# A change to a kernel

A Trainium2 kernel in raw Bass. Each change is traced through the code before it is run; then its result is given, and at the end why.

## The inputs

From the reference program:

~~~python
D_MODEL = 1024
BATCH = 1
SEQ = 128
DEPTH = 2
DEC_BATCH = 1
DEC_SEQ = 256
PAST_LEN = 128
GRID_W = 64
N_EVEN = (DEPTH + 1) // 2
N_ODD = DEPTH // 2
NORM_EPS = 1e-6
ROPE_BASE = 10000.0
HA = 4
DKA = 128
DVA = 128
GLA_CHUNK = 16
HB = 4
DKB = 128
DVB = 128
MLSTM_CHUNK = 64
HQ_C = 8
HKV_C = 2
G_C = HQ_C // HKV_C
HD_C = 64
WINDOW = 128
BAND_BLOCK = 128
H_D = 8
D_CQ = 384
D_C = 256
NOPE = 64
ROPE = 32
VD = 64
Q_BLOCK = 128
D_FF = -(-8 * D_MODEL // (3 * 256)) * 256
MIX_EVEN = HA * DVA + HB * DVB
MIX_ODD = HQ_C * HD_C + H_D * VD
EVEN_SPLITS = (HA * DKA, HA * DKA, HA * DKA, HA * DVA, HA * DVA, HB * DKB, HB * DKB, HB * DVB, HB * DVB, 4 * HB)
ODD_SPLITS = (HQ_C * HD_C, HKV_C * HD_C, HKV_C * HD_C, D_CQ, D_C, ROPE)
P_EVEN = sum(EVEN_SPLITS)
P_ODD = sum(ODD_SPLITS)
F32 = jnp.float32
kernel_name = 'hybrid_diffusion_prefix_trunk_step'
~~~

The reference program's inputs, by name, type and shape:

~~~text
x_prompt: float32 [1, 128, 1024]
x_sample: float32 [1, 256, 1024]
state_hgrn: float32 [1, 1, 2, 4, 128, 128]
state_mlstm_c: float32 [1, 1, 2, 4, 128, 128]
state_mlstm_n: float32 [1, 1, 2, 4, 128]
state_mlstm_m: float32 [1, 1, 2, 4]
cache_swa_k: float32 [1, 1, 128, 2, 64]
cache_swa_v: float32 [1, 1, 128, 2, 64]
cache_mla_ckv: float32 [1, 1, 128, 256]
cache_mla_krope: float32 [1, 1, 128, 32]
c: float32 [1, 1024]
c_ctx: float32 [1024]
w_in_even: float32 [1, 1024, 4624]
hgrn_lower_bounds: float32 [2, 2, 512]
hgrn_norm_g: float32 [1, 128]
mlstm_gate_bias: float32 [1, 4, 4]
mlstm_norm_g: float32 [1, 128]
w_out_even: float32 [1, 1024, 1024]
w_in_odd: float32 [1, 1024, 1440]
swa_sink: float32 [1, 8]
mla_q_norm_g: float32 [1, 384]
mla_w_uq: float32 [1, 384, 768]
mla_kv_norm_g: float32 [1, 256]
mla_w_uk: float32 [1, 256, 512]
mla_w_uv: float32 [1, 256, 512]
w_out_odd: float32 [1, 1024, 1024]
ada_w: float32 [2, 1024, 6144]
ada_b: float32 [2, 6144]
norm1_g: float32 [2, 1024]
norm2_g: float32 [2, 1024]
ffn_w1: float32 [2, 1024, 2816]
ffn_w3: float32 [2, 1024, 2816]
ffn_w2: float32 [2, 2816, 1024]
final_norm_g: float32 [1024]
~~~

## The kernel

This version passes the check below. Parts that the changes do not touch are left out, as marked.

~~~python
from contextlib import ExitStack
import numpy as np
import concourse.bass as bass
from concourse import mybir
F32 = mybir.dt.float32
F32R = mybir.dt.float32r
I32 = mybir.dt.int32
ALU = mybir.AluOpType
ACT = mybir.ActivationFunctionType
AX = mybir.AxisListType
P = 128
D = 1024
DT = D // P
# ... lines 14 to 18 left out
FF = 2816
FT = FF // P
# ... lines 21 to 27 left out
PR = 3
# ... lines 29 to 32 left out
for _name, _k in (("c", 8), ("c_ctx", 8), ("norm1_g", 16), ("norm2_g", 16), ("final_norm_g", 8),
                  ("hgrn_lower_bounds", 16), ("hgrn_norm_g", 1), ("mlstm_norm_g", 1),
                  ("mla_q_norm_g", 3), ("mla_kv_norm_g", 2), ("state_mlstm_n", 8)):
    ROWS[_name] = (_n, _k)
    _n += _k
# ... lines 38 to 44 stand in the diff
NCONST = _n
for _name, _k in (("swa_cos", 256), ("swa_sin", 256), ("mla_cos", 256), ("mla_sin", 256), ("swa_turn", 128),
# ... lines 47 to 50 left out
def shape_constants():
    out = np.zeros((P, NALL), np.float32)
    def put(name, value):
        a, k = CONSTS[name]
# ... lines 55 to 61 stand in the diff
        ax, half = d // 2, d // 4
        inv = (10000.0 ** (-np.arange(0, ax, 2, dtype=np.float32) / ax)).astype(np.float32)
        cos, sin = np.zeros((d, TL), np.float32), np.zeros((d, TL), np.float32)
        turn = np.zeros((d, d), np.float32)
        for a, at in ((0, rows), (1, cols)):
# ... lines 67 to 85 left out
    put("band1", np.where(t < s, -BIG, 0).astype(np.float32))
    rep = np.zeros((P, P), np.float32)
# ... lines 88 to 100 stand in the diff
            return range(at, at + n)
        at += n
    raise KeyError(place)
# ... lines 104 to 122 stand in the diff
    ada("norm1")
    add("up0", FT - 2, DT, 256, 2)
    add("down0", 16, 11, 128)
    add("in1", 2, DT, 256)
# ... lines 127 to 139 stand in the diff
    units = plan_units()
    RAW, SPLIT = 3, 2
    number = {(n, i): u for u, (n, i, _, _) in enumerate(units)}
    native = [n.startswith("ada") for n, _, _, _ in units]
    split_units = [u for u in range(len(units)) if not native[u]]
    split_index = {u: s for s, u in enumerate(split_units)}
    native_index = {u: s for s, u in enumerate(u for u in range(len(units)) if native[u])}
    ctx = ExitStack()
    with ctx:
        def sb(name, shape, dt=F32):
            return ctx.enter_context(nc.sbuf_tensor(name, shape, dt))
        def sem(name):
            return ctx.enter_context(nc.semaphore(name))
        X = sb("X", [P, DT, T])
        h_hi = sb("h_hi", [P, DT, T], F32R)
        h_lo = sb("h_lo", [P, DT, T], F32R)
        raw = [sb(f"raw{i}", [P, 2048]) for i in range(RAW)]
        w_hi = [sb(f"w_hi{i}", [P, 2048], F32R) for i in range(SPLIT)]
        w_lo = [sb(f"w_lo{i}", [P, 2048], F32R) for i in range(SPLIT)]
        const = sb("const", [P, NCONST])
# ... lines 160 to 166 stand in the diff
        oml = sb("oml", [P, 8])
        bound_exp = sb("bound_exp", [P, 3, 8])
# ... lines 169 to 189 left out
        PF, SI = PFSI[:, 0], PFSI[:, 1]
# ... lines 191 to 200 left out
        u_hi, u_lo, sa, uf, vada_raw = overlay([
            ("u_hi", [P, FT, T], F32R), ("u_lo", [P, FT, T], F32R), ("sa", [P, 2, T], F32), ("uf", [P, 2, T], F32),
            ("vada_raw", [P, 2, 2048], F32)])
# ... lines 204 to 207 left out
        def cst(name):
            a, k = CONSTS[name]
            return const[:, a:a + k] if a < NCONST else const_odd[:, a - NCONST:a - NCONST + k]
        ident, ones = cst("ident"), cst("ones")
# ... lines 212 to 249 left out
            def fill(self, pe, key):
                m = self.at[key] = len(self.at)
                if m >= self.n:
                    pe.wait_ge(self.free[m % self.n], m // self.n)
                return self.places[self.banks[m % self.n]]
            def filled(self, eng, key):
                eng.wait_ge(self.done, self.at[key] + 1)
                return self.places[self.banks[self.at[key] % self.n]]
            def read(self, key):
                return self.free[self.at[key] % self.n]
            def was_read(self, eng, key):
                eng.wait_ge(self.read(key), self.at[key] // self.n + 1)
        dense = Ring("dense", [0, 1, 2])
        adas = Ring("ada", [3, 4])
# ... lines 264 to 269 left out
        S = {}
# ... lines 271 to 288 left out
        release = {}
        raw_need, seen = [], [0] * RAW
        pieces = {u: (2 if n.startswith("up") else 6 if n == "uq" else 3 if n == "out1" else 4 if n == "in1" and i < 2 else 1)
                  for u, (n, i, _, _) in enumerate(units)}
        for u in range(len(units)):
            seen[u % RAW] += 16 * pieces[u]
# ... lines 295 to 301 stand in the diff
        def mix_part(h, tile):
# ... lines 303 to 307 left out
        marks = {}
        def mark(mm, key):
            marks[key] = len(marks) + 1
            mm.then_inc(S["half_used"], 1)
# ... lines 312 to 318 left out
        def sides(ap, w):
# ... lines 320 to 332 stand in the diff
            def three(out, terms, first=True, last=True):
                for j, (s_hi, s_lo, m_hi, m_lo) in enumerate(terms):
                    pe.matmul(out, s_hi, m_hi, start=first and j == 0, stop=False)
# ... lines 336 to 353 stand in the diff
                        if k == DT - 1:
                            mm.then_inc(dense.done, 1)
                release[u] = (dense.done, dense.at[keys[1]] + 1)
# ... lines 357 to 369 stand in the diff
                if last:
                    mm.then_inc(dense.done, 1)
                    release[u] = (dense.done, dense.at[key] + 1)
                return bk
            def turn(ring, key, parts):
                bk = ring.fill(pe, key)
                for at, src in parts:
# ... lines 377 to 425 stand in the diff
                    pe.wait_ge(S["sq_ready"], 2 * n + i + 1)
                    mm = pe.matmul(out[:, 0:T], ones, sq[:, i, :], start=i == 0, stop=i == 1)
                mm.then_inc(misc.done, 1)
# ... lines 429 to 435 left out
            def ffn(l, ready):
                first_features([("gate", l, 0), ("up", l, 0)], number[(f"up{l}", 0)], ready)
                for f in range(1, FT):
                    u = number[(f"up{l}", f)]
# ... lines 440 to 456 stand in the diff
                            mm = three(out, [(*weight(u, 11, k, 0), u_hi[:, f, :], u_lo[:, f, :])],
# ... lines 458 to 461 left out
                    mm.then_inc(dense.done, 1)
                    release[u] = (dense.done, dense.at[("down", l, m)] + 1)
                    if l == 1 and m:
                        turn_y(m - 1)
# ... lines 466 to 479 stand in the diff
                    turn(dense, ("x", c, g), [(j * P, xtok[:, c, (4 * g + j) * P:(4 * g + j + 1) * P])
# ... lines 481 to 484 left out
            turn(misc, "ada_b", [(0, ada_rows[:, :])])
# ... lines 486 to 495 stand in the diff
                features(("in0", j), *in0(j * P))
            def level(i):
                pe.wait_ge(S["level_ready"], i + 1)
                for c in range(NCH):
# ... lines 500 to 505 left out
                    mm.then_inc(misc.done, 1)
# ... lines 507 to 539 left out
            def hgrn_end(j):
# ... lines 541 to 554 left out
                elif j == 17:
                    for c in range(NCH):
                        misc.was_read(pe, ("level", len(LEVELS) - 1, c))
                    for c in range(NCH):
# ... lines 559 to 563 left out
                        for h in range(H):
# ... lines 565 to 570 left out
                            for a, (s, m) in enumerate(terms):
                                mm = pe.matmul(o, s, m, start=h == 0 and a == 0,
# ... lines 573 to 580 stand in the diff
                else:
# ... lines 582 to 608 left out
            def inner(j):
# ... lines 610 to 616 left out
                mm.then_inc(mix.done, 1)
# ... lines 618 to 625 left out
            pe.wait_ge(S["n0_in"], 1)
# ... lines 627 to 633 stand in the diff
                if j % 2 and j < 2 * H - 1:
# ... lines 635 to 643 stand in the diff
            pe.transpose(out[0:8, 0:P], C_new[:, :, P], ident).then_inc(mix.done, 1)
            turn_head(2 * H - 1)
# ... lines 646 to 687 left out
            pe.matmul(out[:, 0:T], cst("rep")[96:128, :], krr[96:128, :], start=True, stop=True).then_inc(misc.done, 1)
            misc.was_read(pe, ("rep",))
            rotate(("rot", 5), turn_m, kr4[:, P:T])
# ... lines 691 to 696 stand in the diff
                for j in range(2):
# ... lines 698 to 716 left out
            def scores(n, job):
# ... lines 718 to 724 stand in the diff
# ... lines 725 to 766 left out
            def values(n, job):
                kind, part, pairs, t, k0, nk = job
                turned_in.was_read(pe, ("pT", n))
                first, last = ends[n]
                if first:
                    pv_bank[0] = pvs.fill(pe, ("pv", job_tile[n]))
                for i, j in enumerate(pairs):
                    at = i * P if part == "ctx" else (t - 1) * P
                    for k in range(nk // P):
                        chunk = k0 // P + k
                        for x in range(2):
                            v = (vt[:, chunk, 64 * x:64 * x + 64] if kind == "swa"
                                 else vm[:, chunk, (2 * j + x) * 64:(2 * j + x) * 64 + 64])
                            mm = pe.matmul(pv_bank[0][64 * x:64 * x + 64, at:at + P], v,
                                           pT[:, n % 2, 384 * x + i * nk + k * P:384 * x + i * nk + (k + 1) * P],
                                           start=k == 0 and at == 0, stop=k == nk // P - 1, skip_group_check=True)
                if last:
                    mm.then_inc(pvs.done, 1)
                else:
                    mark(mm, ("pv", n))
            pv_bank = [None]
            pe_own = [0]
            for n in range(len(jobs) + VALUE_LAG):
# ... lines 790 to 793 left out
                if n >= VALUE_LAG:
                    values(n - VALUE_LAG, jobs[n - VALUE_LAG])
# ... lines 796 to 802 stand in the diff
# ... lines 803 to 807 left out
            mm.then_inc(misc.done, 1)
        @block.sync
        def _(sp):
            w = {"in0": I["w_in_even"][0], "in1": I["w_in_odd"][0], "out0": I["w_out_even"][0],
# ... lines 812 to 818 stand in the diff
                    sp.dma_start(xtok[:, 0, :], I["x_prompt"][0]).then_inc(S["x_in"], 16)
                    sp.dma_start(xtok[:, 1:3, :], I["x_sample"][0].rearrange("(c p) d -> p c d", p=P))\
                        .then_inc(S["x_in"], 16)
                if u >= RAW:
                    last = u - RAW
# ... lines 824 to 830 stand in the diff
                    pieces_of = [(dst[:, :, 0:P], k_first(I["ffn_w1"][l])[:, :, i * P:(i + 1) * P]),
                                 (dst[:, :, P:2 * P], k_first(I["ffn_w3"][l])[:, :, i * P:(i + 1) * P])]
# ... lines 833 to 838 stand in the diff
                    src = k_first(w["in1"])[:, :, 0:512].rearrange("p k (g j e) -> p k g j e", g=2, j=4)
                    to = dst.rearrange("p k (j g e) -> p k g j e", j=2, g=2)
                    pieces_of = [(to[:, :, g, j], src[:, :, g, 2 * i + j]) for g in range(2) for j in range(2)]
                elif name == "out1":
                    cols = slice(i * 256, i * 256 + 256)
                    swa = w["out1"][0:512, cols].rearrange("(x j e) n -> e x j n", x=2, j=4)
                    pieces_of = [(dst[64 * x:64 * x + 64, 0:4, :], swa[:, x]) for x in range(2)]
# ... lines 846 to 861 left out
        def _(pool):
# ... lines 863 to 871 left out
            for s, u in enumerate(split_units):
# ... lines 873 to 876 left out
                for at in range(0, n, 512):
# ... lines 878 to 884 stand in the diff
            split_at = [0]
            def step(ins):
                own[0] += 1
                ins.then_inc(S["act_own"], 1)
# ... lines 889 to 910 left out
            def norm(n, base):
                act.preload_act_table_set("natural_log_exp_and_others")
                bk = misc.filled(act, ("stat", n))
                act.activation(rstd[:, 0, :], bk[:, 0:T], ACT.Ln, bias=eps_col[:, :], scale=1.0 / D)\
                    .then_inc(misc.read(("stat", n)), 1)
                misc.was_read(act, ("stat", n))
                act.activation(rstd[:, 0, :], rstd[:, 0, :], ACT.Exp, scale=-0.5).then_inc(S["rstd_ready"], 1)
                if n < 4:
                    l, k = n // 2, 3 * (n % 2)
                    for m in range(DT):
                        act.wait_ge(S["ht_ready"], base + m + 1)
                        for c, a, b in ((1, 0, TC), (0, TC, T)):
                            ins = act.activation(h_hi[:, m, a:b], ht[:, m % 2, a:b], ACT.Identity,
                                                 bias=mod[:, l, 8 * k + m, c:c + 1])
                        ins.then_inc(S["hhi_ready"], 1)
            def out_projection(l, n):
                for m in range(DT):
                    ahead(f"out{l}", m // 2, end_of(f"up{l}", FT))
                split_to(split_index[number[(f"up{l}", 0)]] + SPLIT)
# ... lines 930 to 943 stand in the diff
                for f in range(FT):
# ... lines 945 to 950 left out
                    act.activation(sa[:, f % 2, :], bk[:, 0:T], ACT.Silu).then_inc(dense.read(("gate", l, f)), 1)
# ... lines 952 to 980 left out
            act.dma_start(row_in[:, 0:8], I["swa_sink"]).then_inc(S["small_in"], 16)
# ... lines 982 to 989 left out
            norm(0, 0)
# ... lines 991 to 997 stand in the diff
                h = j % 4
                dst, f = ((q, ACT.Silu), (PF, ACT.Sigmoid), (SI, ACT.Sigmoid))[j // 4]
                act.activation(dst[:, h, :], bk[:, 0:T], f).then_inc(dense.read(("in0", j)), 1)
# ... lines 1001 to 1126 left out
            cache = [(cin_k[:], I["cache_swa_k"].rearrange("b n t h e -> (b n t) (h e)")),
# ... lines 1128 to 1134 stand in the diff
            norm(2, 24)
            end = end_of("uv", 2)
# ... lines 1137 to 1254 left out
        def _(dve):
# ... lines 1256 to 1258 left out
            def step(ins):
                own[0] += 1
                ins.then_inc(S["dve_own"], 1)
                dve.wait_ge(S["dve_own"], own[0])
            biases_made = [0]
# ... lines 1264 to 1283 stand in the diff
                g = vec[:, ROWS[f"norm{n % 2 + 1}_g"][0] + 8 * l:][:, 0:8]
                step(dve.tensor_tensor(gain[:, n], gain[:, n], g.unsqueeze(2).to_broadcast([P, 8, 2]), ALU.mult))
            def norm(n, base, place):
                l, k = n // 2, 3 * (n % 2)
                def low(m):
                    dve.wait_ge(S["hhi_ready"], base + m + 1)
                    for c, a, b in ((1, 0, TC), (0, TC, T)):
                        ins = dve.scalar_tensor_tensor(h_lo[:, m, a:b], ht[:, m % 2, a:b], mod[:, l, 8 * k + m, c:c + 1],
                                                       h_hi[:, m, a:b].bitcast(F32), ALU.add, ALU.subtract)
                    ins.then_inc(S["h_ready"], 1)
                dve.wait_ge(S["rstd_ready"], n + 1)
                for m in range(DT):
                    if m >= 2:
                        dve.wait_ge(S["h_ready"], base + m - 1)
                    for c, a, b in ((1, 0, TC), (0, TC, T)):
                        ins = dve.scalar_tensor_tensor(ht[:, m % 2, a:b], X[:, m, a:b], gain[:, n, m, c:c + 1],
                                                       rstd[:, 0, a:b], ALU.mult, ALU.mult)
# ... lines 1301 to 1308 stand in the diff
                    step(dve.tensor_tensor(sq[:, 0, :], X[:, 0, :], X[:, 0, :], ALU.mult))
                elif m < DT - 1:
                    step(dve.tensor_tensor(sq[:, 1, :], X[:, m, :], X[:, m, :], ALU.mult))
                    ins = dve.tensor_tensor(sq[:, 0, :], sq[:, 0, :], sq[:, 1, :], ALU.add)
                    if m < DT - 2:
                        step(ins)
                    else:
                        ins.then_inc(S["sq_ready"], 1)
# ... lines 1317 to 1335 left out
            def ffn(l):
                def low_u(f):
                    dve.wait_ge(S["uhi_ready"], FT * l + f + 1)
                    dve.tensor_tensor(u_lo[:, f, :], uf[:, f % 2, :], u_hi[:, f, :].bitcast(F32), ALU.subtract)\
                        .then_inc(S["u_ready"], 1)
                for f in range(FT):
                    dense.was_read(dve, ("gate", l, f))
                    bk = dense.filled(dve, ("up", l, f))
                    if f >= 2:
                        dve.wait_ge(S["u_ready"], FT * l + f - 1)
                    dve.tensor_tensor(uf[:, f % 2, :], sa[:, f % 2, :], bk[:, 0:T], ALU.mult)\
                        .then_inc(dense.read(("up", l, f)), 1)
# ... lines 1348 to 1360 stand in the diff
                for m in range(DT):
# ... lines 1362 to 1376 stand in the diff
                    dve.tensor_copy(X[:, 4 * g:4 * g + 4, c * P:(c + 1) * P],
                                    bk[:, :].rearrange("p (j t) -> p j t", j=4)).then_inc(dense.read(("x", c, g)), 1)
            bk = misc.filled(dve, "vec")
            dve.tensor_copy(vec[:, :], bk[:, 0:NROWS]).then_inc(misc.read("vec"), 1)
            bk = misc.filled(dve, "ada_b")
            dve.tensor_copy(ada_b_col[:, :], bk[:, 0:96]).then_inc(misc.read("ada_b"), 1)
            bk = misc.filled(dve, "rowb")
# ... lines 1384 to 1395 stand in the diff
# ... lines 1396 to 1509 left out
            for d in range(2):
                bk = misc.filled(dve, ("kv", 2 + d))
                for h in range(H):
# ... lines 1513 to 1519 stand in the diff
            m0 = rowb[:, 24:32].rearrange("p (d h) -> p d h", d=2).unsqueeze(1).to_broadcast([P, NCH, 2, H])
            dve.tensor_tensor(ss, m0, mc, ALU.subtract).then_inc(S["m_cols"], 1)
            dve.wait_ge(S["m_cols"], 2)
            dve.engine_nop().then_inc(dense.read("m_cols"), 1)
            for c in range(NCH):
                bk = misc.filled(dve, ("hg_o", c))
                dve.tensor_copy(o_hg[:, c], bk[:, :].rearrange("p (h v) -> p h v", h=H))\
                    .then_inc(misc.read(("hg_o", c)), 1)
# ... lines 1528 to 1581 left out
            def head_low(i):
# ... lines 1583 to 1585 left out
                dve.scalar_tensor_tensor(h_lo[:, i, :], bk[:, 0:T], g, h_hi[:, i, :].bitcast(F32), ALU.mult, ALU.subtract)\
                    .then_inc(mix.read(("head", i)), 1)
                mix.was_read(dve, ("head", i))
                dve.engine_nop().then_inc(S["h_ready"], 1)
            def sum_head(h):
                dve.wait_ge(S["ml_sq"], h + 1)
# ... lines 1592 to 1598 stand in the diff
                if j < 2 * H - 1:
                    weights(j + 1)
# ... lines 1601 to 1607 stand in the diff
                        scale_head(h)
# ... lines 1609 to 1611 left out
                for i in TURN_HEADS.get(j, ()):
# ... lines 1613 to 1618 stand in the diff
            head_low(2 * H - 1)
# ... lines 1620 to 1623 left out
            dve.wait_ge(S["s_out"], 16)
# ... lines 1625 to 1631 stand in the diff
                kind = "swa" if i < 5 else "mla"
# ... lines 1633 to 1636 left out
                dve.tensor_tensor(rt[:, 1, :], bk[:, 0:TL], cst(kind + "_sin"), ALU.mult)\
                    .then_inc(misc.read(("rot", i)), 1)
# ... lines 1639 to 1651 left out
            for k in range(5):
# ... lines 1653 to 1656 left out
                else:
# ... lines 1658 to 1663 stand in the diff
                              ckv_hi[:, :, T:TK].bitcast(F32), ALU.subtract).then_inc(misc.read(("cache",)), 1)
            rope(6)
            rope(7)
            for n in range(len(jobs) + VALUE_LAG):
                if n < len(jobs):
                    kind, part, pairs, t, k0, nk = jobs[n]
# ... lines 1670 to 1684 left out
                if 1 <= n <= len(jobs):
# ... lines 1686 to 1692 left out
                    for x in range(2):
                        for i in range(np_):
                            c = x * np_ + i
                            p = pr[:, (n - 1) % PR, 384 * x + i * nk:384 * x + (i + 1) * nk]
                            ins = dve.tensor_scalar(p, p, s_[:, 4, c:c + 1], None, ALU.mult)
                    ins.then_inc(S["p_ready"], 1)
                if n >= VALUE_LAG and ends[n - VALUE_LAG][1]:
# ... lines 1700 to 1702 left out
                    dve.tensor_tensor(mix_part(h_lo, tile), mix_bank(bk, tile), mix_part(h_hi, tile).bitcast(F32),
                                      ALU.subtract).then_inc(pvs.read(("pv", tile)), 1)
# ... lines 1705 to 1711 stand in the diff
            dve.wait_ge(S["y_rstd_ready"], 1)
# ... lines 1713 to 1724 left out
def kernel(**inputs):
# ... lines 1726 to 1728 left out
    arrays, I, O = {}, {}, []
# ... lines 1730 to 1732 left out
        I[name] = nc.dram_tensor(f"in_{name}", a.shape, mybir.dt.from_np(a.dtype), kind="ExternalInput").ap()
    for i, shape in enumerate(_OUTS):
        O.append(nc.dram_tensor(f"out_{i}", shape, F32, kind="ExternalOutput").ap())
# ... lines 1736 to 1738 left out
~~~

## The check

Each version is built for the chip and then run in the instruction-level simulator with its race detector on. The run must end, and the outputs must be finite and agree with the reference within bounds. A version can fail by a data race, a semaphore race, a deadlock, NaN or inf, wrong values, a read of memory that it has not written, or a refusal by the build. The simulator fills memory that was never written with NaN and refuses most reads of bytes that still belong to an earlier tile.

## Change 1, to the kernel above

~~~diff
--- before.py
+++ after.py
@@ -38,7 +38,7 @@
 NROWS = _n
 CONSTS = {}
 _n = 0
-for _name, _k in (("ident", 128), ("ones", 128), ("strips", 2), ("levels", 8 * 128),
+for _name, _k in (("ident", 128), ("ones", 128), ("levels", 8 * 128),
                   ("tri_f", 128), ("tri_b", 128), ("big_f", 128), ("big_b", 128)):
     CONSTS[_name] = (_n, _k)
     _n += _k
@@ -55,7 +55,6 @@
         out[:value.shape[0], a:a + k] = value.reshape(value.shape[0], k)
     put("ident", np.eye(P, dtype=np.float32))
     put("ones", np.ones((P, P), np.float32))
-    put("strips", np.tile(np.eye(32, 2, dtype=np.float32), (4, 1)))
     pos = np.arange(TL)
     rows, cols = (pos // 64).astype(np.float32), (pos % 64).astype(np.float32)
     for name, d, n in (("swa", 64, 2), ("mla", 32, 4)):
@@ -88,13 +87,12 @@
     rep[96:] = np.tile(np.eye(32, dtype=np.float32), (1, 4))
     put("rep", rep)
     return out
-ADA_PLACES = {"start": 4, "norm0": 1, "hgrn_norm": 1, "mlstm": 4, "mlstm_norm": 1, "norm1": 1, "ffn0": 10,
-              "norm2": 1, "norm3": 1}
-assert sum(ADA_PLACES.values()) == 24
-VADA, VADA_UP = 2 * ADA_PLACES["ffn0"], 12
+ADA_PLACES = {"start": 8, "levels": 4, "mlstm": 8, "mlstm_norm": 2, "norm1": 2, "ffn0": 20, "norm2": 2, "cq": 2}
+assert sum(ADA_PLACES.values()) == 48
+VADA, VADA_UP = ADA_PLACES["ffn0"], 12
 VADA_AT_UP = {3 + 3 * n // 2: n for n in range(VADA_UP)}
 VADA_AT_DOWN = {n: VADA_UP + n for n in range(VADA - VADA_UP)}
-def ada_pairs(place):
+def ada_units(place):
     at = 0
     for name, n in ADA_PLACES.items():
         if name == place:
@@ -104,19 +102,20 @@
 def plan_units():
     units = []
     add = lambda name, n, kt, cols, first=0: units.extend((name, first + i, kt, cols) for i in range(n))
-    def ada(place, pairs=None):
-        units.extend((f"ada{p // 12}", 2 * (p % 12) + i, DT, 256)
-                     for p in (ada_pairs(place) if pairs is None else pairs) for i in range(2))
-    ada("start", range(0, 3))
+    def ada(place, first=0, end=None):
+        units.extend((f"ada{n // 24}", n % 24, 2, 1024) for n in ada_units(place)[first:end])
+    ada("start", 0, 6)
     add("in0", 1, DT, 256)
-    ada("start", range(3, 4))
+    ada("start", 6)
     add("in0", 6, DT, 256, 1)
     add("gates", 1, DT, 16)
-    add("in0", 9, DT, 256, 7)
-    ada("norm0")
-    add("in0", 2, DT, 256, 16)
+    add("in0", 2, DT, 256, 7)
+    for i in range(4):
+        ada("levels", i, i + 1)
+        add("in0", 1, DT, 256, 9 + i)
+    add("in0", 5, DT, 256, 13)
     add("out0", 2, DT, 256)
-    for place in ("hgrn_norm", "mlstm", "mlstm_norm"):
+    for place in ("mlstm", "mlstm_norm"):
         ada(place)
     add("out0", 2, DT, 256, 2)
     add("up0", 2, DT, 256)
@@ -127,13 +126,12 @@
     ada("norm2")
     add("in1", 3, DT, 256, 2)
     add("in1", 1, DT, 160, 5)
+    ada("cq")
     add("uq", 2, 3, 384)
     add("uk", 2, 2, 256)
     add("uv", 2, 2, 256)
     add("out1", 4, DT, 256)
-    add("up1", 2, DT, 256)
-    ada("norm3")
-    add("up1", FT - 2, DT, 256, 2)
+    add("up1", FT, DT, 256)
     add("down1", 16, 11, 128)
     return units
 def build(nc, I, O):
@@ -160,7 +158,7 @@
         vec = sb("vec", [P, NROWS])
         ada_b_col = sb("ada_b_col", [P, 96])
         cond = sb("cond", [P, DT, 32])
-        ada_row = sb("ada_row", [P, 2, 512])
+        ada_row = sb("ada_row", [P, 2, 256])
         mod = sb("mod", [P, 2, 48, 2])
         gain = sb("gain", [P, 4, DT, 2])
         lb = sb("lb", [P, 8])
@@ -295,7 +293,7 @@
             raw_need.append(seen[u % RAW])
         vada_in = [sem("vada_in0"), sem("vada_in1")]
         raw_in = [S["raw_in0"], S["raw_in1"], S["raw_in2"]]
-        first_vada = ada_pairs("ffn0")[0]
+        first_vada = ada_units("ffn0")[0] // 4
         fetch_at = {("up", f - 1): n for f, n in VADA_AT_UP.items()}
         fetch_at.update({("down", m - 1) if m else ("up", FT - 1): n for m, n in VADA_AT_DOWN.items()})
         block = ctx.enter_context(nc.Block())
@@ -320,13 +318,13 @@
             return ap.rearrange("p (x n) -> p x n", x=2)[:, :, 0:w]
         def sinks(ap, pairs):
             return ap.rearrange("p (x j) -> p x j", x=2)[:, :, pairs[0]:pairs[-1] + 1]
-        vada_at_up = {3 * q + 5: q for q in range(VADA_UP // 2)}
-        vada_at_down = {min(2 * q + 2, DT - 1): VADA_UP // 2 + q for q in range((VADA - VADA_UP) // 2)}
+        vada_at_up = {f + 1: n // 4 for f, n in VADA_AT_UP.items() if n % 4 == 3}
+        vada_at_down = {min(m + 1, DT - 1): n // 4 for m, n in VADA_AT_DOWN.items() if n % 4 == 3}
+        lo_need = [0]
+        for u in split_units:
+            lo_need.append(lo_need[-1] + (units[u][2] * units[u][3] + 511) // 512)
         @block.tensor
         def _(pe):
-            def raw_unit(u):
-                pe.wait_ge(raw_in[u % RAW], raw_need[u])
-                return raw[u % RAW][:, 0:2048].rearrange("p (k n) -> p k n", k=DT)
             def weight(u, kt, k, c, n=P):
                 at = units[u][3] * k + c
                 return w_hi[split_index[u] % SPLIT][:, at:at + n], w_lo[split_index[u] % SPLIT][:, at:at + n]
@@ -336,18 +334,24 @@
                     pe.matmul(out, s_hi, m_lo, start=False, stop=False)
                     mm = pe.matmul(out, s_lo, m_hi, start=False, stop=last and j == len(terms) - 1)
                 return mm
-            def unit_ready(u):
-                pe.wait_ge(S["lo_ready"], split_index[u] + 1)
+            lo_seen = [0]
+            def unit_ready(u, k=None):
+                s, n = split_index[u], units[u][3]
+                need = lo_need[s + 1] if k is None else lo_need[s] + (n * (k + 1) + 511) // 512
+                if need > lo_seen[0]:
+                    pe.wait_ge(S["lo_ready"], need)
+                    lo_seen[0] = need
             def features(key, u, c, k_tiles=DT, x=(h_hi, h_lo), n=T):
                 out = dense.fill(pe, key)[:, 0:n]
-                unit_ready(u)
-                three(out, [(*weight(u, k_tiles, k, c), x[0][:, k, 0:n], x[1][:, k, 0:n]) for k in range(k_tiles)])\
-                    .then_inc(dense.done, 1)
+                for k in range(k_tiles):
+                    unit_ready(u, k)
+                    mm = three(out, [(*weight(u, k_tiles, k, c), x[0][:, k, 0:n], x[1][:, k, 0:n])], k == 0, k == k_tiles - 1)
+                mm.then_inc(dense.done, 1)
                 release[u] = (dense.done, dense.at[key] + 1)
             def first_features(keys, u, ready):
                 outs = [dense.fill(pe, key)[:, 0:T] for key in keys]
-                unit_ready(u)
                 for k in range(DT):
+                    unit_ready(u, k)
                     pe.wait_ge(S["h_ready"], ready + k + 1)
                     for i, out in enumerate(outs):
                         mm = three(out, [(*weight(u, DT, k, i * P), h_hi[:, k, :], h_lo[:, k, :])], k == 0, k == DT - 1)
@@ -357,13 +361,13 @@
             def tokens(key, u, c, n, chunk, k_tiles=DT, x=(h_hi, h_lo), out=None, more=False, last=True):
                 bk = dense.fill(pe, key) if out is None else out[0]
                 at = 0 if out is None else out[1]
-                unit_ready(u)
                 terms = []
                 for k in range(k_tiles):
                     w1, w2 = weight(u, k_tiles, k, c, n)
                     s = slice(chunk * P, chunk * P + P)
                     terms.append((x[0][:, k, s], x[1][:, k, s], w1, w2))
                 for j, (s_hi, s_lo, m_hi, m_lo) in enumerate(terms):
+                    unit_ready(u, j)
                     pe.matmul(bk[:, at:at + n], s_hi, m_hi, start=j == 0, stop=False)
                     pe.matmul(bk[:, at:at + n], s_hi, m_lo, start=False, stop=False)
                     mm = pe.matmul(bk[:, at:at + n], s_lo, m_hi, start=False, stop=j == k_tiles - 1)
@@ -377,49 +381,50 @@
                     rows, cols = src.shape
                     tr = pe.transpose(bk[0:cols, at:at + rows], src, const[0:rows, 0:rows])
                 tr.then_inc(ring.done, 1)
-            def vada_half(n):
-                p = first_vada + n // 2
-                if n % 2 == 0:
-                    vada_out[0] = adas.fill(pe, ("ada", p))
+            def strips(out, i, w):
+                for k in range(2):
+                    for g in range(4):
+                        mm = pe.matmul(out[32 * g:32 * g + 32, 0:256], cond[:, 2 * i + k, :], w[:, k, 256 * g:256 * g + 256],
+                                       start=i == 0 and k == 0, stop=i == 3 and k == 1, skip_group_check=True)
+                return mm
+            ada_out = [None]
+            def ada_bank(n):
+                if n % 4 == 0:
+                    ada_out[0] = adas.fill(pe, ("ada", n // 4))
+                return ada_out[0]
+            def vada_step(n):
                 pe.wait_ge(vada_in[n % 2], 16 * (n // 2 + 1))
-                mm = strips(vada_out[0], n % 2, vada_raw[:, n % 2, :].rearrange("p (k n) -> p k n", k=DT))
-                if n % 2:
+                at = 4 * first_vada + n
+                mm = strips(ada_bank(at), n % 4, vada_raw[:, n % 2, :].rearrange("p (k n) -> p k n", k=2))
+                if n % 4 == 3:
                     mm.then_inc(adas.done, 1)
                 else:
                     mm.then_inc(S["vada_half"], 1)
-            vada_out = [None]
-            def strips(out, i, w):
-                for k in range(DT):
-                    g = k % 4
-                    mm = pe.matmul(out[32 * g:32 * g + 32, 256 * i:256 * i + 256], cond[:, k, :], w[:, k, :],
-                                   start=i == 0 and k < 4, stop=k >= 4, skip_group_check=True)
-                return mm
             columns_made = [0]
             def columns_to(end):
                 while columns_made[0] < end:
                     p = columns_made[0]
                     out = adas.fill(pe, ("mod", p))
                     adas.was_read(pe, ("ada", p))
-                    for j in range(4):
-                        mm = pe.matmul(out[:, 2 * j:2 * j + 2], ada_row[:, p % 2, j * P:j * P + P], cst("strips"),
-                                       start=j == 0, stop=True, skip_group_check=True)
-                    mm.then_inc(adas.done, 1)
+                    for j in range(2):
+                        tr = pe.transpose(out[:, j * P:j * P + P], ada_row[:, p % 2, j * P:j * P + P], ident)
+                    tr.then_inc(adas.done, 1)
                     columns_made[0] += 1
-            def modulation(place, pairs=None, between=None):
-                for p in (ada_pairs(place) if pairs is None else pairs):
-                    out = adas.fill(pe, ("ada", p))
-                    for i in range(2):
-                        u = number[(f"ada{p // 12}", 2 * (p % 12) + i)]
-                        mm = strips(out, i, raw_unit(u))
-                        if i == 0:
-                            mark(mm, ("ada", p))
-                            release[u] = (S["half_used"], marks[("ada", p)])
-                            if between is not None:
-                                between()
-                                between = None
-                    mm.then_inc(adas.done, 1)
-                    release[u] = (adas.done, adas.at[("ada", p)] + 1)
-                    columns_to(p)
+            def modulation(place, first=0, end=None, between=None):
+                for n in ada_units(place)[first:end]:
+                    u = number[(f"ada{n // 24}", n % 24)]
+                    pe.wait_ge(raw_in[u % RAW], raw_need[u])
+                    mm = strips(ada_bank(n), n % 4, raw[u % RAW][:, 0:2048].rearrange("p (k n) -> p k n", k=2))
+                    if n % 4 < 3:
+                        mark(mm, ("ada", n))
+                        release[u] = (S["half_used"], marks[("ada", n)])
+                    else:
+                        mm.then_inc(adas.done, 1)
+                        release[u] = (adas.done, adas.at[("ada", n // 4)] + 1)
+                        columns_to(n // 4)
+                    if between is not None:
+                        between()
+                        between = None
             def stat(n):
                 out = misc.fill(pe, ("stat", n))
                 for i in range(2):
@@ -440,17 +445,17 @@
                     features(("gate", l, f), u, 0)
                     features(("up", l, f), u, P)
                     if l == 0 and f in VADA_AT_UP:
-                        vada_half(VADA_AT_UP[f])
+                        vada_step(VADA_AT_UP[f])
                     if f == 1:
-                        columns_to(first_vada if l == 0 else 24)
+                        columns_to(first_vada if l == 0 else 12)
                     if l == 0 and f in vada_at_up:
                         columns_to(first_vada + vada_at_up[f] + 1)
                 for m in range(DT):
                     out = dense.fill(pe, ("down", l, m))[:, 0:T]
                     for half in range(2):
                         u = number[(f"down{l}", 2 * m + half)]
-                        unit_ready(u)
                         for k in range(11):
+                            unit_ready(u, k)
                             f = 11 * half + k
                             if m == 0:
                                 pe.wait_ge(S["u_ready"], FT * l + f + 1)
@@ -466,14 +471,14 @@
                     if l == 0 and m in vada_at_down and m < DT - 1:
                         columns_to(first_vada + vada_at_down[m] + 1)
                     if l == 0:
-                        vada_half(VADA_AT_DOWN[m])
+                        vada_step(VADA_AT_DOWN[m])
                     if l == 0 and m == DT - 1:
                         columns_to(first_vada + vada_at_down[m] + 1)
             pe.wait_ge(S["const_in"], 16)
             pe.wait_ge(S["c_in"], 32)
             turn(misc, "cond", [(0, vec_rows[0:2 * DT, :])])
             misc.was_read(pe, "cond")
-            modulation("start", range(0, 1))
+            modulation("start", 0, 2)
             pe.wait_ge(S["x_in"], 32)
             for c in range(NCH):
                 for g in range(2):
@@ -486,10 +491,10 @@
             pe.wait_ge(S["small_in"], 48)
             out = misc.fill(pe, "rowb")
             pe.matmul(out[:, 0:32], ones[0:1, :], row_in[:, :], start=True, stop=True).then_inc(misc.done, 1)
-            modulation("start", range(1, 3))
+            modulation("start", 2, 6)
             stat(0)
-            modulation("start", range(3, 4))
-            columns_to(4)
+            modulation("start", 6)
+            columns_to(2)
             in0 = lambda c: (number[("in0", c // 256)], c % 256)
             first_features([("in0", 0), ("in0", 1)], number[("in0", 0)], 0)
             for j in range(2, 12):
@@ -573,8 +578,8 @@
                                                stop=h == H - 1 and a == len(terms) - 1, skip_group_check=True)
                         mm.then_inc(misc.done, 1)
             for j in range(6, 18):
-                if j == 16:
-                    modulation("norm0")
+                if 9 <= j < 13:
+                    modulation("levels", j - 9, j - 8)
                 if not 10 <= j < 14:
                     for c in range(NCH):
                         tokens(("in0v", j, c), number[("in0", j)], 0, 256, c)
@@ -627,7 +632,6 @@
             pe.wait_ge(S["ones_in"], 1)
             qk(0)
             states(0)
-            modulation("hgrn_norm")
             for c in range(NCH):
                 misc.was_read(pe, ("hg_o", c))
             for j in range(2 * H):
@@ -635,9 +639,10 @@
                     qk(j // 2 + 1)
                 states(j + 1)
                 inner(j)
-                modulation("mlstm", ada_pairs("mlstm")[j:j + 1])
+                modulation("mlstm", 2 * j, 2 * j + 2)
                 for i in TURN_HEADS.get(j, ()):
                     turn_head(i)
+            columns_to(5)
             modulation("mlstm_norm")
             out = mix.fill(pe, "n_out")
             mix.was_read(pe, ("X", 2 * H))
@@ -691,6 +696,7 @@
             pe.wait_ge(S["cache_in"], 16 * 7)
             turn(misc, ("cache",), [(0, cin_k[:]), (P, cin_r[:].rearrange("p a b -> p (a b)")),
                                     (2 * P, cin_c[:, 0:P]), (3 * P, cin_c[:, P:2 * P])])
+            modulation("cq")
             pe.wait_ge(S["cq_ready"], 3)
             for i in range(2):
                 u = number[("uq", i)]
@@ -718,7 +724,7 @@
                 kind, part, pairs, t, k0, nk = job
                 if n == 0:
                     pe.wait_ge(S["roped"], 8)
-                    adas.was_read(pe, ("ada", ada_pairs("norm2")[-1]))
+                    adas.was_read(pe, ("ada", 11))
                     dense.was_read(pe, ("vm", 3))
                     misc.was_read(pe, ("cache",))
                     misc.was_read(pe, ("ctx_cache",))
@@ -796,7 +802,7 @@
             for tile in dict.fromkeys(job_tile):
                 pvs.was_read(pe, ("pv", tile))
             out_projection(1, 16)
-            modulation("norm3", between=lambda: stat(3))
+            stat(3)
             ffn(1, 32)
             turn_y(DT - 1)
             out = misc.fill(pe, "y_stat")
@@ -812,7 +818,7 @@
                  "out1": I["w_out_odd"][0], "uk": I["mla_w_uk"][0], "uv": I["mla_w_uv"][0],
                  "ada0": I["ada_w"][0], "ada1": I["ada_w"][1]}
             k_first = lambda a: a.rearrange("(k p) n -> p k n", p=P)
-            sp.dma_start(const[:, 0:258], I["shape_constants"][:, 0:258]).then_inc(S["const_in"], 16)
+            sp.dma_start(const[:, 0:2 * P], I["shape_constants"][:, 0:2 * P]).then_inc(S["const_in"], 16)
             sp.wait_ge(S["c_in"], 32)
             for u, (name, i, kt, cols) in enumerate(units):
                 if u == 2:
@@ -824,7 +830,7 @@
                     if native[last]:
                         sp.wait_ge(*release[last])
                     else:
-                        sp.wait_ge(S["lo_ready"], split_index[last] + 1)
+                        sp.wait_ge(S["lo_ready"], lo_need[split_index[last] + 1])
                 dst = raw[u % RAW][:, 0:kt * cols].rearrange("p (k n) -> p k n", k=kt)
                 if name[:2] == "up":
                     l = int(name[2])
@@ -833,6 +839,8 @@
                 elif name[:4] == "down":
                     rows = slice(i % 2 * 11 * P, (i % 2 + 1) * 11 * P)
                     pieces_of = [(dst, k_first(I["ffn_w2"][int(name[4])][rows, i // 2 * P:(i // 2 + 1) * P]))]
+                elif name[:3] == "ada":
+                    pieces_of = [(dst, k_first(w[name])[:, i % 4 * 2:i % 4 * 2 + 2, i // 4 * D:i // 4 * D + D])]
                 elif name == "gates":
                     pieces_of = [(dst, k_first(I["w_in_even"][0])[:, :, WE - 16:WE])]
                 elif name == "in1" and i < 2:
@@ -878,7 +886,7 @@
                     to = min(at + 512, n)
                     ins = pool.tensor_tensor(w_lo[s % SPLIT][:, at:to], raw[u % RAW][:, at:to],
                                              w_hi[s % SPLIT][:, at:to].bitcast(F32), ALU.subtract)
-                ins.then_inc(S["lo_ready"], 1)
+                    ins.then_inc(S["lo_ready"], 1)
         @block.scalar
         def _(act):
             own = [0]
@@ -930,14 +938,14 @@
             def fetch_vada(step_key):
                 if step_key in fetch_at:
                     n = fetch_at[step_key]
-                    p = first_vada + n // 2
-                    if n >= 2 and n % 2:
-                        adas.filled(act, ("ada", p - 1))
+                    p = first_vada + n // 4
+                    if n >= 2 and (n - 2) % 4 == 3:
+                        adas.filled(act, ("ada", first_vada + (n - 2) // 4))
                     elif n >= 2:
-                        act.wait_ge(S["vada_half"], n // 2)
-                    at = 256 * (2 * (p % 12) + n % 2)
-                    act.dma_start(vada_raw[:, n % 2, :].rearrange("p (k n) -> p k n", k=DT),
-                                  I["ada_w"][p // 12].rearrange("(k p) n -> p k n", p=P)[:, :, at:at + 256])\
+                        act.wait_ge(S["vada_half"], n - 1 - (n - 1) // 4)
+                    r, at = n % 4 * 2, D * (p % 6)
+                    act.dma_start(vada_raw[:, n % 2, :].rearrange("p (k n) -> p k n", k=2),
+                                  I["ada_w"][p // 6].rearrange("(k p) n -> p k n", p=P)[:, r:r + 2, at:at + D])\
                         .then_inc(vada_in[n % 2], 16)
             def ffn(l, n):
                 end = end_of(f"up{l}", FT)
@@ -991,7 +999,7 @@
             split_to(SPLIT)
             act.wait_ge(S["bounds_ready"], 1)
             act.activation(bound_exp[:, 0:2, :], bound_exp[:, 0:2, :], ACT.Exp).then_inc(S["bounds_exp"], 1)
-            act.dma_start(const[:, 258:NCONST], I["shape_constants"][:, 258:NCONST]).then_inc(S["rest_in"], 16)
+            act.dma_start(const[:, 2 * P:NCONST], I["shape_constants"][:, 2 * P:NCONST]).then_inc(S["rest_in"], 16)
             for j in range(12):
                 ahead("in0", j // 2)
                 bk = dense.filled(act, ("in0", j))
@@ -1128,7 +1136,7 @@
                      (vt[:, 3, :], I["cache_swa_v"].rearrange("b n t h e -> (b n t) (h e)")),
                      (cin_c[:], I["cache_mla_ckv"].rearrange("b n t e -> (b n t) e"))]
             cache += [(cin_r[:, i, :], I["cache_mla_krope"].rearrange("b n t e -> (b n t) e")) for i in range(4)]
-            adas.filled(act, ("ada", first_vada + VADA // 2 - 1))
+            adas.filled(act, ("ada", first_vada + VADA // 4 - 1))
             act.dma_start(const_odd[:, :], I["shape_constants"][:, NCONST:NALL]).then_inc(S["odd_in"], 16)
             for dst, src in cache:
                 act.dma_start(dst, src).then_inc(S["cache_in"], 16)
@@ -1264,20 +1272,25 @@
             def biases_to(end):
                 while biases_made[0] < end:
                     p = biases_made[0]
-                    l, t = p // 12, 4 * (p % 12)
+                    l, t = p // 6, 8 * (p % 6)
                     bk = adas.filled(dve, ("mod", p))
-                    dve.tensor_tensor(mod[:, l, t:t + 4, :], bk[:, 0:8].rearrange("p (j c) -> p j c", c=2),
-                                      ada_b_col[:, 48 * l + t:48 * l + t + 4].unsqueeze(2).to_broadcast([P, 4, 2]),
+                    dve.tensor_tensor(mod[:, l, t:t + 8, :].rearrange("p (g j) c -> p j g c", j=2),
+                                      bk[:, 0:256].rearrange("p (j g w) -> p j g w", j=2, g=4)[:, :, :, 0:2],
+                                      ada_b_col[:, 48 * l + t:48 * l + t + 8].rearrange("p (g j) -> p j g", j=2)
+                                      .unsqueeze(3).to_broadcast([P, 2, 4, 2]),
                                       ALU.add).then_inc(adas.read(("mod", p)), 1)
                     adas.was_read(dve, ("mod", p))
                     biases_made[0] += 1
-            def modulation(place, pairs=None):
-                for p in (ada_pairs(place) if pairs is None else pairs):
-                    bk = adas.filled(dve, ("ada", p))
-                    if ("mod", p - 2) in adas.at:
-                        adas.filled(dve, ("mod", p - 2))
-                    dve.tensor_copy(ada_row[:, p % 2, :], bk[:, :]).then_inc(adas.read(("ada", p)), 1)
-                    biases_to(p)
+            def take_rows(p):
+                bk = adas.filled(dve, ("ada", p))
+                if ("mod", p - 2) in adas.at:
+                    adas.filled(dve, ("mod", p - 2))
+                dve.tensor_copy(ada_row[:, p % 2, :], bk[:, 0:256]).then_inc(adas.read(("ada", p)), 1)
+                biases_to(p)
+            def modulation(place, first=0, end=None):
+                for n in ada_units(place)[first:end]:
+                    if n % 4 == 3:
+                        take_rows(n // 4)
             def gains(n):
                 l, k = n // 2, 1 + 3 * (n % 2)
                 step(dve.tensor_scalar(gain[:, n], mod[:, l, 8 * k:8 * k + 8, :], 1.0, None, ALU.add))
@@ -1301,8 +1314,8 @@
                     ins.then_inc(S["ht_ready"], 1)
                     if m:
                         low(m - 1)
-                    if place is not None:
-                        modulation(place, ada_pairs(place)[m:m + 1])
+                    if place is not None and m == 0:
+                        modulation(place)
                 low(DT - 1)
             def add_squares(n, m):
                 if m == 0:
@@ -1348,13 +1361,12 @@
                     if f:
                         low_u(f - 1)
                     if l == 0:
-                        if f in VADA_AT_UP and VADA_AT_UP[f] % 2:
-                            p = first_vada + VADA_AT_UP[f] // 2
-                            modulation("ffn0", range(p, p + 1))
+                        if f in VADA_AT_UP and VADA_AT_UP[f] % 4 == 3:
+                            take_rows(first_vada + VADA_AT_UP[f] // 4)
                         if f in vada_at_up:
                             biases_to(first_vada + vada_at_up[f] + 1)
                     if f == 1:
-                        biases_to(first_vada if l == 0 else 24)
+                        biases_to(first_vada if l == 0 else 12)
                 low_u(FT - 1)
                 if l == 0:
                     gains(2)
@@ -1362,15 +1374,14 @@
                     residual(("down", l, m), 2 * l + 2, l, m, 5)
                     if l == 1 and m:
                         take_y(m - 1)
-                    if l == 0 and VADA_AT_DOWN[m] % 2:
-                        p = first_vada + VADA_AT_DOWN[m] // 2
-                        modulation("ffn0", range(p, p + 1))
+                    if l == 0 and VADA_AT_DOWN[m] % 4 == 3:
+                        take_rows(first_vada + VADA_AT_DOWN[m] // 4)
                     if l == 0 and m in vada_at_down:
                         biases_to(first_vada + vada_at_down[m] + 1)
             dve.memset(eps_col[:, :], EPS).then_inc(S["dve_own"], 1)
             own[0] += 1
             dve.memset(cond[:, :, :], 0.0).then_inc(S["cond_clear"], 1)
-            modulation("start", range(0, 1))
+            modulation("start", 0, 2)
             for c in range(NCH):
                 for g in range(2):
                     bk = dense.filled(dve, ("x", c, g))
@@ -1384,12 +1395,12 @@
             dve.tensor_copy(rowb[:, :], bk[:, 0:32]).then_inc(misc.read("rowb"), 1)
             misc.was_read(dve, "rowb")
             step(dve.tensor_scalar(neg_sink[:, :], rowb[:, 0:8], -1.0, None, ALU.mult))
-            modulation("start", range(1, 2))
+            modulation("start", 2, 4)
             dense.was_read(dve, ("x", NCH - 1, 1))
             for m in range(DT):
                 add_squares(0, m)
-            modulation("start", range(2, 4))
-            biases_to(4)
+            modulation("start", 4)
+            biases_to(2)
             gains(0)
             norm(0, 0, None)
             b0, b1 = col("hgrn_lower_bounds")[:, 0:8], col("hgrn_lower_bounds")[:, 8:16]
@@ -1513,7 +1524,7 @@
                     ins = dve.scalar_tensor_tensor(S1[:, d, h, :], S0[:, d, h, :], tot[:, d, h:h + 1], bk[:, h * P:(h + 1) * P],
                                                    ALU.mult, ALU.add)
                 ins.then_inc(misc.read(("kv", 2 + d)), 1)
-            modulation("norm0")
+            modulation("levels")
             bk = dense.filled(dve, "m_cols")
             mc = bk[:, 0:24].rearrange("p (c d h) -> p c d h", c=NCH, d=2)
             dve.tensor_tensor(em, GB[:, :, 2:4, :], mc, ALU.add).then_inc(S["m_cols"], 1)
@@ -1592,7 +1603,6 @@
                 dve.tensor_reduce(rms_ml[:, h], ml_sq[:, h], AX.X, ALU.add).then_inc(S["ml_sum"], 1)
             dve.memset(state_part[:, :, 0, :], 0.0).then_inc(S["zeros_in"], 1)
             weights(0)
-            modulation("hgrn_norm")
             dve.wait_ge(S["hg_sq"], 1)
             dve.tensor_reduce(rms_hg, hg_sq, AX.X, ALU.add).then_inc(S["hg_sum"], 1)
             for j in range(2 * H):
@@ -1601,7 +1611,7 @@
                 if j >= 2 and j % 2 == 0:
                     sum_head(j // 2 - 1)
                 finish(j)
-                modulation("mlstm", ada_pairs("mlstm")[j:j + 1])
+                modulation("mlstm", 2 * j, 2 * j + 2)
                 if j == 0:
                     dve.wait_ge(S["hg_rstd"], 1)
                     for h in range(H):
@@ -1613,6 +1623,7 @@
                     head_low(i)
             sum_head(H - 1)
             modulation("mlstm_norm")
+            biases_to(5)
             gains(1)
             dve.wait_ge(S["ml_rstd"], H)
             scale_head(2 * H - 1)
@@ -1625,7 +1636,7 @@
             dve.wait_ge(S["m_sent"], 16)
             dve.wait_ge(S["c_sent"], 32)
             ffn(0)
-            norm(2, 24, "norm2")
+            norm(2, 24, None)
             def rope(i):
                 x = (qc[:, i, P:T] if i < 4 else kT[:, P:T] if i == 4 else kr4[:, P:T] if i == 5
                      else qr[:, i - 6, P:T])
@@ -1658,6 +1669,7 @@
                     dve.tensor_tensor(ckv_lo[:, k - 3, 0:T], ckvf[:, k - 3, :], ckv_hi[:, k - 3, 0:T].bitcast(F32),
                                       ALU.subtract).then_inc(S["ckv_ready"], 1)
             rope(5)
+            modulation("cq")
             dve.wait_ge(S["cache_ready"], 1)
             bk = misc.filled(dve, ("cache",))
             dve.tensor_tensor(ckv_lo[:, :, T:TK], bk[:, 2 * P:512].rearrange("p (k t) -> p k t", k=2),
@@ -1705,7 +1717,7 @@
             for m in range(DT):
                 residual(("out", 1, m), 3, 1, m, 2)
             dense.was_read(dve, ("out", 1, 7))
-            norm(3, 32, "norm3")
+            norm(3, 32, None)
             dve.wait_ge(S["odd_sent"], 64)
             ffn(1)
             take_y(DT - 1)
~~~

### Trace

1. Hunks in order.
- `strips` constant removed, so ident/ones are const columns 0:256 and NCONST falls by 2.
- ADA_PLACES becomes 48 units in 12 groups of four; `plan_units` is reordered.
- `ada_row` shrinks to [P,2,256].
- `lo_need` makes lo_ready count 512-column chunks, with per-k waits on PE.
- PE: `strips`, `ada_bank`, `vada_step`, `columns_to`, `modulation` are rewritten. "levels" and "cq" appear; "norm0", "hgrn_norm", "norm3" go.
- SP gets the new const split, the lo_need wait and an ada source slice.
- Pool increments once per chunk.
- ACT `fetch_vada` is re-counted.
- DVE gets `biases_to`, `take_rows`, and moved calls.

2. Do the groups match the columns? start 0..7 (groups 0,1), levels 8..11 (2), mlstm 12..19 (3,4), mlstm_norm+norm1 20..23 (5), ffn0 24..43 (6..10), norm2+cq 44..47 (11). The sum is 48 and first_vada = 24//4 = 6. Unit n loads row blocks `i % 4 * 2` to +2 and columns `i // 4 * D`, with i = n%24. Its size is 2*1024 = 2048, one raw slot, one piece, need 16. `cond[:, 2 * i + k, :]` with i = n%4 pairs with those rows.

3. Does PSUM accumulation survive? Quadrant g receives eight matmuls, start only at i=0,k=0. The Trainium skill's PSUM page says `first_mm` clears the bank over the quadrants written, so four starts in four quadrants do not disturb one another. Only columns 0:256 are written, and only `bk[:, 0:256]` is read. Unused cond columns are zeroed, so all 128 partitions are finite.

4. Is the layout right after the transposes? Transpose j gives column 32g+c = condition c of feature 256g+128j+p, hence mod tile 2g+j. `"p (j g w) -> p j g w"` has w=32, sliced 0:2. The output uses `(g j)` in p j g c order, as does the bias. All are [P,2,4,2]: three free dims, one PSUM input, fp32, SBUF output. The skill names three 3-D patterns for this instruction; with partitions carried separately, three free dims fit.

5. Does the two-slot adas ring stay ordered? Fill order: ada0 m0, ada1 m1, mod0 m2, mod1 m3, ada2 m4, ada3 m5, mod2 m6, ada4 m7, mod3 m8, mod4 m9, ada5 m10, mod5 m11, then ada6 m12, mod6 m13, up to ada11 m22, mod11 m23. `done` is compared with at+1, so no mod may be filled while an ada is open. Start: `columns_to` works only after n=7. mlstm: n=12..15 close ada3, then mod2. `columns_to(5)` comes before mlstm_norm opens ada5. ffn0 f=1 comes after norm1 closes ada5. No inversion arises.

6. Could a fill wait for a reader queued behind it? ada2 (slot 0) needs mod0 read: DVE does that in `modulation("start", 4)`. mod1 needs ada1 read, which `take_rows(1)` supplies before biases_to(2). mod4 needs ada4 read, supplied by DVE at j=3. ada5 needs mod3, read in take_rows(4)'s biases_to(4). Slices for j=4..7 are empty on both engines.

7. ada_row slot p%2: take_rows(p) waits for mod p-2. For p=4, mod2 is made at n=15; for p=11, mod9 was made at down m=4. Group 11 stays in slot 1 from cq until mod11 at ffn(1) f=1, with no take_rows in between.

8. vada. Steps n=0,1,2,3 run at f=3,4,6,7; mod6 at f=8; ada7 opens at f=9. n=11 is f=19, mod8 at 20. Down: n=12 at m=0, n=15 at m=3, mod9 at m=4 before step 16, n=19 at m=7, then mod10. DVE takes rows at the same steps. ACT fetch n waits for `n - 1 - (n - 1) // 4`: n=2 gives 1 (step 0); n=4 gives 3 (steps 0,1,2); n=6 gives 4 (step 4); n=19 gives 14, the non-closing steps in 0..17. n=5 waits for ada6 done (step 3). Each fetch thus follows the last read of its buffer. Final step 19 closes ada10, the key ACT waits for before the cache loads.

9. Are modulations ready for users? gains(0) needs group 1: biases_to(2). gains(1) needs group 4: biases_to(5). The out0 gate is group 2, the down0 gate group 5, made at f=1. gains(2) needs group 7, made at f=14. norm3 needs groups 9 and 10, made in down0. The down1 gate is group 11, `biases_to(12)` at f=1.

10. lo_ready: a 2048 unit gives 4, gates (128) 1, a down unit (1408) 3, in1's 160-wide unit (1280) 3; Pool's loop gives the same ceilings if its n is kt*cols, a left-out line. For a 256-wide unit, k=0 needs ceil(256/512)=1, k=1 1, k=2 2, k=7 4. For down, k=3 needs 1, k=4 2, k=10 3. The last k demands the whole unit, so a release still implies Pool finished. SP waits for lo_need[s+1]. `lo_seen` skips only waits already met on the same in-order engine.

11. Does GPSIMD core skew break chunk counts? The skill says an instruction completes only when all eight cores finish; each core is FIFO, so the increments stand in chunk order.

12. Raw ring around levels: A0, I9, A1, I10, A2, I11, A3, I12. I10 reuses A0's slot, released at the top of j=9, before I9's tokens. That modulation needs raw data and ada2's free slot, nothing later from ACT. ACT's `ahead` body is left out, so whether an early split precedes work that PE needs in j=8 cannot be settled. in0 count: 1+6+2+4+5 = 18, indices intact.

13. cq: cq0 reuses in1 3's slot and cq1 in1 4's, both freed by splits. uq1 needs cq0's mark, given before PE waits for cq_ready. DVE's `modulation("cq")` follows rope(5), so rot 5 is already read and PE can reach the strips. The scores wait `("ada", 11)`, read there. The open bank between norm2 and cq belongs to adas; printed ring use there is misc and dense.

14. Removed blocks: norm0, hgrn_norm and norm3 disappear on PE and DVE together; stat(3) stays. `between` runs after unit 22 or 44, as a half unit did. marks are numbered in trace order and release tuples match. The const load 0:256 covers ident and ones, and ACT loads from 256.

15. No fault follows from printed lines. The riskiest new access is the ada bank held open over several phases (bank 3 or 4), closed by the fill order in step 5 and `adas.was_read(pe, ("ada", 11))`. The remaining doubt is a wait cycle through left-out ACT splitting. The expectation is that it passes.

Verdict before the run: it passes the check (chance of passing: 80 in 100).

### Result

The version passed the check. It also gave the right result on a Trainium2 chip.

## Why change 1 passed

A near version deadlocked:

~~~text
DeadlockException: Deadlock detected!
simulate(): machine quiescent with 21 timeline(s) still parked — deadlock:
  core 0 I-10225: parked on SemWait { wait: SyncWait { sync_type: semaphore, id: 104, ant_name: Some("ada_filled"), wait_mode: sem_ge_imm, wait_value: Some(11), wait_reg: None }, receive_overhead_ns: 7 }
  core 0 I-1937: parked on SemWait { wait: SyncWait { sync_type: semaphore, id: 149, ant_name: Some("ht_ready"), wait_mode: sem_ge_imm, wait_value: Some(16), wait_reg: None }, receive_overhead_ns: 12 }
[cut]
~~~

From that version to this one:

~~~diff
--- before.py
+++ after.py
@@ -643,6 +643,6 @@
                 for i in TURN_HEADS.get(j, ()):
                     turn_head(i)
+            columns_to(5)
             modulation("mlstm_norm")
-            columns_to(5)
             out = mix.fill(pe, "n_out")
             mix.was_read(pe, ("X", 2 * H))
~~~

The likeliest place to break was the new four-unit group, because `adas` counts completed fills in fill order. `filled` waits for `self.at[key] + 1`, so no later fill may be awaited while an earlier one is unfinished if closing that earlier one depends on the waiting engine. `mlstm_norm` holds only units 20 and 21 of group 5; `norm1` brings 22 and 23, and only 23 does `mm.then_inc(adas.done, 1)`. In the passing order `columns_to(5)` comes first: mod 4 takes fill index 9, with indices 0 to 8 already complete, so `biases_to(5)` waits for 10 and gets it. Group 5 then opens at index 10.

In the near version `modulation("mlstm_norm")` opens group 5 at index 9 and mod 4 becomes index 10. DVE's `biases_to(5)` waits for 11. The completions are nine earlier fills plus mod 4, which makes 10. The message's parked `ada_filled` wait of 11 is that number. The eleventh needs unit 23 in `norm1`. DVE is parked before `gains(1)` and `scale_head(2 * H - 1)`, on which the tensor queue likely depends before it reaches `norm1`; those bodies are partly left out. The `ht_ready` wait of 16 is likely a consequence.

The deciding rule comes from the code and the message confirms its number. The passing order also gave the right result on the chip.

The trace in hindsight. Step 5 decided it: it stated that `done` is compared with at+1 and that `columns_to(5)` comes before `mlstm_norm` opens ada5. Its indices recount correctly: mod3 m8, mod4 m9, ada5 m10, mod11 m23. The near version's wait of 11 is what that order avoids. The counts in steps 7, 8 and 10 also recount. 

Steps 10 and 12 rested on left-out lines: Pool's `n`, and the body of `ahead`. Step 13's claim of which rings are used between `norm2` and `cq` covered printed lines only. The result settles the open doubt in steps 12 and 15 of a wait cycle through the ACT splitting: this version has none.

To carry over. When a change spreads one bank's accumulation over several phases of a ring whose readers wait on a single completion count, number every fill by hand and check that nothing filled after the open bank is awaited before that bank is closed.
